# Two-layer hybrid transformer with FFN, latent attention and compressed sparse attention

A Trainium2 kernel in Tile, and a series of changes to it. Each change is traced through the code, then its result is given.

The kernel runs two layers of FFN, a mixer of two attention kinds, and a second FFN, with most fp32 products made of three matmuls (`mm3`) over a high part and a low part of each operand. `Stream` brings the weights in plan order: `load` fills a ring of three `raw` tiles by DMA, `pump` copies each to a `hi` tile on ScalarE, and `sub_lo` on VectorE writes the matching `lo` tile; `hi` and `lo` have four slots each, guarded by `live`. In the attention loop `run_units` sets `hold`, so subtractions wait in `late` until `finish` emits them, after the scores of a step, in `values` or inside `get`. The steps listed in `FILL` and `BUILD` put gate, value, compression and projection work between scores, transposes and value products. Tile adds the semaphores and slot waits that follow from the order in which the code emits the instructions.

## The inputs

The reference program's inputs, by name, type and shape:

~~~text
x: float32 [1, 512, 1024]
ln_f1_g: float32 [2, 1024]
ln_f1_b: float32 [2, 1024]
ffn1_wg: float32 [2, 1024, 2816]
ffn1_wu: float32 [2, 1024, 2816]
ffn1_wd: float32 [2, 2816, 1024]
w_in: float32 [2, 1024, 3768]
q_norm_g: float32 [2, 256]
w_uq: float32 [2, 256, 768]
kv_norm_g: float32 [2, 128]
w_ukv: float32 [2, 128, 1024]
cmp_pe_k: float32 [2, 32, 64]
cmp_k_w1: float32 [2, 2048, 128]
cmp_k_b1: float32 [2, 128]
cmp_k_w2: float32 [2, 128, 64]
cmp_pe_v: float32 [2, 32, 64]
cmp_v_w1: float32 [2, 2048, 128]
cmp_v_b1: float32 [2, 128]
cmp_v_w2: float32 [2, 128, 64]
w_proj_mla: float32 [2, 512, 1024]
w_proj_nsa: float32 [2, 512, 1024]
w_out: float32 [2, 1024, 1024]
ln_mix_g: float32 [2, 1024]
ln_mix_b: float32 [2, 1024]
ffn2_wg: float32 [2, 1024, 2816]
ffn2_wu: float32 [2, 1024, 2816]
ffn2_wd: float32 [2, 2816, 1024]
ln_f2_g: float32 [2, 1024]
ln_f2_b: float32 [2, 1024]
~~~

## The kernel

This version passes the check below. Parts that the changes do not touch are left out, as marked.

~~~python
from contextlib import ExitStack
import numpy as np
import concourse.bass as bass
import concourse.tile as tile
from concourse import mybir
from concourse._compat import with_exitstack
F32 = mybir.dt.float32
F32R = mybir.dt.float32r
BF16 = mybir.dt.bfloat16
AF = mybir.ActivationFunctionType
ALU = mybir.AluOpType
AX = mybir.AxisListType
D = 1024
T = 512
L = 2
FF = 2816
NF = FF // 128
KB = D // 128
TB = T // 128
ALPHA = (2 * L) ** 0.25
LN_EPS = 1e-5
RMS_EPS = 1e-6
NEG = -1e30
COL_A = 0
COL_B = 416
COL_C = 928
COL_D = 1312
COL_GM = 1720
COL_GN = 2744
RAW_RING = 3
HI_RING = 4
LOOK = 2
NSLAB = 54
LOOK_TAIL = 5
LOOK_HEAD = 4
STEP_SPLITS = 1
TAIL = {NF: 5, KB: 4}
FILL = {u: [] for u in range(-1, 25)}
BUILD = {u: [] for u in range(25)}
def _fill():
    def put(u, *names):
        FILL[u].extend(names)
    take = iter([f"m{m}{h}" for m in range(4, KB) for h in "ab"] + [f"n{m}{h}" for m in range(KB) for h in "ab"])
    put(-1, "keys")
    put(11, "c2")
    put(12, "ct0")
    for i in range(4):
        put(i, f"v{i}")
    for u, n in zip(range(4, 24), (2, 2, 2, 2, 1, 1, 1, 1, 1, 1, 1, 1, 1, 1, 1, 1, 1, 1, 1, 1)):
        put(u, *[next(take) for _ in range(n)])
        if u >= 9 and u % 2:
            put(u, f"p{(u - 9) // 2}")
    put(4, "cb0")
    put(5, "qt00", "qt01", "cb1")
    put(6, "qt02", "qt03", "kt00", "kt01", "cw00")
    put(7, "kt02", "kt03", "cw01")
    put(8, "cw10", "ch0")
    put(9, "cw11")
    put(10, "ch1", "cg")
    put(11, "cs0")
    put(14, "qt10", "qt11", "qt12", "qt13")
    put(15, "kt10", "kt11", "kt12", "kt13")
    put(18, "cs1")
    put(19, "ct1")
    def build(u, *names):
        BUILD[u].extend(names)
    build(2, "cl0")
    build(3, "ql0", "kl0", "cl1")
    build(4, "qb0", "vl0")
    build(5, "kb0", "cx0")
    build(6, "cx1")
    build(7, "w0")
    build(12, "ql1", "kl1", "vl1")
    build(13, "qb1")
    build(14, "kb1")
    build(16, "w1")
    for u in range(9, 25, 2):
        build(u - 1, f"pl{(u - 9) // 2}")
_fill()
CST = {}
def _cst_layout():
    off = 0
    for name, n in (("ident", 128), ("mask", 128), ("cmask", 128), ("blk", 128), ("kcc", 128), ("kss", 128),
                    ("qcc", 128), ("qss", 128), ("ncc", 64), ("nss", 64), ("rowv", 1), ("mhalf", 8)):
        CST[name] = (off, n)
        off += n
    return off
NCST = _cst_layout()
def stat_chunk(name, l, c0):
    return [(name, l, k, c0, c0 + 128) for k in range(KB)]
def tok_chunks(l, c0, c1):
    return [[("w_in", l, 2 * c + j, c0, c1) for j in range(2)] for c in range(KB // 2)]
def uq_chunk(l, half):
    return [("w_uq", l, k, half * 384, half * 384 + 384) for k in range(2)]
def ukv_chunk(l):
    return [("w_ukv", l, 0, 0, 1024)]
def w1_chunk(l, kind, jh):
    return [("cmp_k_w1" if kind == 0 else "cmp_v_w1", l, 8 * jh + j, 0, 128) for j in range(8)]
def w2_chunk(l):
    return [("cmp_k_w2", l, 0, 0, 64), ("cmp_k_w2", l, 0, 0, 64), ("cmp_v_w2", l, 0, 0, 64)]
def proj_chunk(l, name, m):
    return [(name, l, k, c * 128, c * 128 + 128) for c in (m, m + 1) for k in range(4)]
def down_chunk(name, l, dh, i):
    return [(name, l, 2 * i + j, dh * 512, dh * 512 + 512) for j in range(2)]
def gate_chunk(l, which, m):
    return stat_chunk("w_in", l, (COL_GM if which == "m" else COL_GN) + m * 128)
def layer_plan(l):
    p = []
    def add(c, tail=False):
        p.append((c, tail))
    def down(name, nkb):
        n = nkb // 2
        for dh in range(2):
            for i in range(n):
                add(down_chunk(name, l, dh, i), dh == 1 and i >= n - TAIL[nkb])
    def ffn(n):
        for fi in range(NF):
            add(stat_chunk(n + "_wg", l, fi * 128))
            add(stat_chunk(n + "_wu", l, fi * 128))
        down(n + "_wd", NF)
    def tok(c0, c1):
        for c in tok_chunks(l, c0, c1):
            add(c)
# ... lines 124 to 131 left out
    for names in FILL.values():
        for n in names:
            if n == "keys":
                tok(COL_C, COL_D)
            elif n == "v0":
                tok(COL_D, COL_GM)
            elif n[0] in "mn" and n[-1] == "a":
                add(gate_chunk(l, n[0], int(n[1])))
            elif n[:2] == "cw":
                add(w1_chunk(l, int(n[2]), int(n[3])))
            elif n == "c2":
                add(w2_chunk(l))
            elif n[0] == "p" and n[1] in "0246":
                add(proj_chunk(l, "w_proj_mla", int(n[1])))
    for m in range(0, KB, 2):
        add(proj_chunk(l, "w_proj_nsa", m))
    down("w_out", KB)
    ffn("ffn2")
    return p
def full_plan():
    return [c for l in range(L) for c in layer_plan(l)]
def width(chunk):
    return sum(c[4] - c[3] for c in chunk)
@with_exitstack
def hybrid_kernel(ctx: ExitStack, tc: tile.TileContext, x, wflat, lnp, rmsg, small, cst, out):
    nc = tc.nc
    const = ctx.enter_context(tc.tile_pool(name="const", bufs=1))
    rings = ctx.enter_context(tc.tile_pool(name="rings", bufs=1))
    slabs = ctx.enter_context(tc.tile_pool(name="slabs", bufs=NSLAB))
    work = ctx.enter_context(tc.tile_pool(name="work", bufs=2))
    psum = ctx.enter_context(tc.tile_pool(name="psum", bufs=8, space=bass.MemoryType.PSUM))
    dram = ctx.enter_context(tc.tile_pool(name="dram", bufs=1, space=bass.MemoryType.DRAM))
    def slab(name, dt=F32):
        return slabs.tile([128, 512], dt, tag="slab", name=name)
    def bank(name):
        return psum.tile([128, 512], F32, tag="bank", name=name)
    def f(ap):
        return ap.bitcast(F32)
    tt = nc.vector.tensor_tensor
    stt = nc.vector.scalar_tensor_tensor
    act = nc.scalar.activation
    mm = nc.tensor.matmul
    def sub_lo(o, src, hi):
        tt(out=o, in0=src, in1=f(hi), op=ALU.subtract)
    def mm3(o, lh, ll, rh, rl, start, stop):
        mm(o, lh, rh, start=start, stop=False)
        mm(o, lh, rl, start=False, stop=False)
        mm(o, ll, rh, start=False, stop=stop)
    class Chunk:
        def __init__(self, hi, lo, w):
            self.hi, self.lo, self.w = hi, lo, w
        def h(self, a, b):
            return self.hi[a // self.w][:, a % self.w:a % self.w + b - a]
        def l(self, a, b):
            return self.lo[a // self.w][:, a % self.w:a % self.w + b - a]
    class Stream:
        def __init__(self):
            self.plan = full_plan()
            self.n_dma = self.n_split = self.n_low = self.n_got = self.live = 0
            self.off = 0
            self.hold = False
            self.late = []
            self.look = LOOK
            self.most = len(self.plan)
            self.raw = {}
            self.parts = {}
        def load(self):
            while self.n_dma < len(self.plan) and self.n_dma < self.n_low + RAW_RING:
                i = self.n_dma
                n = width(self.plan[i][0])
                t = rings.tile([128, 1024], F32, tag="raw", bufs=RAW_RING, name=f"raw{i}")
                nc.sync.dma_start(
                    out=t[:, 0:n],
                    in_=wflat[self.off:self.off + 128 * n].rearrange("(p n) -> p n", p=128))
                self.off += 128 * n
                self.raw[i] = t
                self.n_dma += 1
        def finish(self):
            for a in self.late:
                sub_lo(*a)
            self.late = []
            self.n_low = self.n_split
            self.load()
        def ahead(self, look, most=HI_RING):
            self.look, self.most = look, self.n_split + most
            self.pump()
            self.look, self.most = LOOK, len(self.plan)
        def pump(self):
            self.load()
            while self.n_split < min(self.n_dma, self.most):
                i = self.n_split
                chunk, tail = self.plan[i]
                look = LOOK_TAIL if tail else LOOK_HEAD if self.n_got and self.plan[self.n_got - 1][1] else self.look
                if i >= self.n_got + look or (not tail and self.live >= HI_RING):
                    break
                n = width(chunk)
                if tail:
                    w = 512
                    hi = [slab(f"whi{i}", F32R) for _ in range(2)]
                    lo = [slab(f"wlo{i}", F32R) for _ in range(2)]
                else:
                    w = 1024
                    hi = [rings.tile([128, w], F32R, tag="hi", bufs=HI_RING, name=f"hi{i}")]
                    lo = [rings.tile([128, w], F32R, tag="lo", bufs=HI_RING, name=f"lo{i}")]
                    self.live += 1
                r = self.raw.pop(i)
                for j in range(0, n, w):
                    e = min(w, n - j)
                    act(out=hi[j // w][:, 0:e], in_=r[:, j:j + e], func=AF.Copy)
                    self.late.append((lo[j // w][:, 0:e], r[:, j:j + e], hi[j // w][:, 0:e]))
                self.parts[i] = Chunk(hi, lo, w)
                self.n_split += 1
                if not self.hold:
                    self.finish()
        def get(self, chunk):
            i = self.n_got
            assert self.plan[i][0] == chunk, (i, self.plan[i], chunk)
            self.n_got += 1
            if not self.hold or i not in self.parts:
                self.pump()
            self.finish()
            return self.parts.pop(i)
        def done(self):
            self.live -= 1
            if not self.hold:
                self.pump()
    W = Stream()
    ct = const.tile([128, NCST], F32, name="ct")
    def cs(name):
        o, n = CST[name]
        return ct[:, o:o + n]
    ident = cs("ident")
    idb = const.tile([128, 128], BF16, name="idb")
    maskb = const.tile([128, 128], BF16, name="maskb")
    cmaskb = const.tile([128, TB, 1, 32], BF16, name="cmaskb")
    xTh = const.tile([128, KB, T], F32R, name="xTh")
    xTl = const.tile([128, KB, T], F32R, name="xTl")
    spill = [dram.tile([128, D], F32, name=f"spill{tb}") for tb in range(TB)]
    xt = {}
    pend = []
    def transpose_x(tb):
        for q in range(2):
            b = bank("xtp")
            for j in range(4):
                nc.tensor.transpose(b[:, j * 128:(j + 1) * 128], xt[tb, q][:, j * 128:(j + 1) * 128], ident)
            bv = b.rearrange("p (k t) -> p k t", k=4)
            h = xTh[:, q * 4:q * 4 + 4, tb * 128:(tb + 1) * 128]
            act(out=h, in_=bv, func=AF.Copy)
            sub_lo(xTl[:, q * 4:q * 4 + 4, tb * 128:(tb + 1) * 128], bv, h)
    def stat_mms(o, ch, c0, c1, kbs, start, stop):
        kbs = list(kbs)
        for k in kbs:
            mm3(o[:, c0:c1], ch.h(k * 128, k * 128 + 128), ch.l(k * 128, k * 128 + 128),
                xTh[:, k, c0:c1], xTl[:, k, c0:c1], start and k == kbs[0], stop and k == kbs[-1])
    def head_tiles(chunks, name):
        chs = [W.get(c) for c in chunks]
        bs = [bank(f"{name}{i}") for i in range(len(chs))]
        for b, ch in zip(bs, chs):
            stat_mms(b, ch, 0, 256, range(KB), True, True)
        while pend:
            pend.pop(0)()
        for b, ch in zip(bs, chs):
            stat_mms(b, ch, 256, 512, range(KB), True, True)
            W.done()
        return bs
    def ln_load(idx, l):
        gb = []
        for w in range(2):
            for q in range(2):
                t = slab(f"gb{w}{q}")
                nc.sync.dma_start(out=t, in_=lnp[idx, w, l:l + 1, q * 512:(q + 1) * 512].to_broadcast([128, 512]))
                gb.append(t)
        return gb
    def residual(tb, q, ps, c, st):
        r = xt[tb, q]
        stt(out=r, in0=r, scalar=float(c), in1=ps, op0=ALU.mult, op1=ALU.add)
        nc.vector.bn_stats(out=st[:, q, :], in_=r)
    def ln_block(tb, st, eps, gb):
        mv = work.tile([128, 2], F32, tag="mv", name="mv")
        nc.vector.bn_aggr(out=mv, in_=st)
        rs = work.tile([128, 1], F32, tag="rs", name="rs")
# ... lines 313 to 320 left out
    def down(lhs, nkb, wname, l, c, eps, ln_idx, last):
        st = {tb: work.tile([128, 2, 6], F32, tag=f"st{tb}", bufs=1, name="st") for tb in range(TB)}
        def mms(b, tb, i, ch):
            for j in range(2):
                kb = 2 * i + j
                lh, ll = lhs[kb]
                cols = slice(tb * 128, (tb + 1) * 128)
                mm3(b, lh[:, cols], ll[:, cols], ch.h(j * 512, j * 512 + 512), ch.l(j * 512, j * 512 + 512),
                    kb == 0, kb == nkb - 1)
# ... lines 330 to 347 left out
        def fin(tb):
            if last:
                for q in range(2):
                    nc.sync.dma_start(out=out[tb * 128:(tb + 1) * 128, q * 512:(q + 1) * 512], in_=xt[tb, q])
            else:
                transpose_x(tb)
# ... lines 354 to 362 left out
        else:
            pend.append(lambda: fin(TB - 1))
    def ffn(l, n, ln_idx, last):
        hT = []
        def act_part(fi, g, u):
# ... lines 368 to 373 left out
            act(out=h, in_=t, func=AF.Copy)
            sub_lo(lo, t, h)
            hT.append((h, lo))
        chunks = [[stat_chunk(n + w, l, fi * 128) for w in ("_wg", "_wu")] for fi in range(NF)]
        heads = head_tiles(chunks[0] + chunks[1], "ffh")
        act_part(0, *heads[0:2])
        act_part(1, *heads[2:4])
        for fi in range(2, NF):
            gu = []
            for c in chunks[fi]:
                gu.append(bank("gu"))
                stat_mms(gu[-1], W.get(c), 0, T, range(KB), True, True)
                W.done()
            act_part(fi, *gu)
        down(hT, NF, n + "_wd", l, 4 * ALPHA, 16 * LN_EPS, ln_idx, last)
    def rope(dst, src, cc, ss, nh, rot):
        h = rot // 2
        a = work.tile([128, 8, 32], F32, tag="ra", name="ra")[:, 0:nh, 0:rot]
        b = work.tile([128, 8, 32], F32, tag="rb", name="rb")[:, 0:nh, 0:rot]
        tt(out=a, in0=src, in1=cc.to_broadcast([128, nh, rot]), op=ALU.mult)
        tt(out=b[:, :, 0:h], in0=src[:, :, h:rot], in1=ss[:, :, 0:h].to_broadcast([128, nh, h]), op=ALU.mult)
        tt(out=b[:, :, h:rot], in0=src[:, :, 0:h], in1=ss[:, :, h:rot].to_broadcast([128, nh, h]), op=ALU.mult)
        tt(out=dst, in0=a, in1=b, op=ALU.add)
    def table(name, tb, rot):
        return cs(name)[:, tb * rot:(tb + 1) * rot].rearrange("p (o r) -> p o r", o=1)
    BANKS = ((2, 0), (3,), (1,))
    SC = {3: (1, 0), 2: (0, 0), 0: (0, 384), 1: (2, 0)}
    PT = {0: (0, 0), 1: (1, 0), 2: (2, 0), 3: (1, 384)}
    class Unit:
        def __init__(self, passes, v, gate=None, prep=None, post_pv=None, o=None, first=True, last=True):
            self.passes, self.v, self.gate, self.prep = passes, v, gate, prep
            self.post_pv, self.o = post_pv, o
            self.first, self.last = first, last
        def scores(self):
            ps = [bank(f"sc{i}") for i in range(3)]
            self.P = [slab(f"P{i}") for i in range(3)]
            pp = self.passes()
            self.nm = work.tile([128, TB], F32, tag="nm", bufs=3, name="nm")
            self.l = work.tile([128, TB], F32, tag="l", bufs=3, name="l")
            for b, qbs in enumerate(BANKS):
                for qb in qbs:
                    off = SC[qb][1]
                    n = (qb + 1) * 128
                    for i, (a, k) in enumerate(pp):
                        mm(ps[b][:, off:off + n], a[:, qb * 128:(qb + 1) * 128], k[:, 0:n], start=i == 0, stop=False)
                    mm(ps[b][:, off + n - 128:off + n], idb, maskb, start=False, stop=True)
                for qb in qbs:
                    off = SC[qb][1]
                    n = (qb + 1) * 128
                    o = ps[b][:, off:off + n]
                    nc.vector.tensor_reduce(out=self.nm[:, qb:qb + 1], in_=o, axis=AX.X, op=ALU.max, negate=True)
                    act(out=self.P[b][:, off:off + n], in_=o, func=AF.Exp, bias=self.nm[:, qb:qb + 1], scale=1.0,
                        accum_out=self.l[:, qb:qb + 1])
        def normalise(self):
            nc.vector.reciprocal(out=self.l, in_=self.l)
            if self.gate is not None:
                tt(out=self.l, in0=self.l, in1=self.gate, op=ALU.mult)
            for qb in (2, 0, 3, 1):
                b, off = SC[qb]
                p = self.P[b][:, off:off + (qb + 1) * 128]
                nc.vector.tensor_scalar(out=p, in0=p, scalar1=self.l[:, qb:qb + 1], scalar2=None, op0=ALU.mult)
        def transpose(self):
            ps = [bank(f"pt{i}") for i in range(3)]
            for kb in (0, 1, 3, 2):
                b, off = PT[kb]
                for qb in range(kb, TB):
                    sb, so = SC[qb]
                    nc.tensor.transpose(ps[b][:, off + (qb - kb) * 128:off + (qb - kb + 1) * 128],
                                        self.P[sb][:, so + kb * 128:so + (kb + 1) * 128], ident)
            self.ph = [slab(f"ph{i}", F32R) for i in range(3)]
            self.pl = [slab(f"pl{i}", F32R) for i in range(3)]
            for b in range(3):
                n = 256 if b == 2 else 512
                act(out=self.ph[b][:, 0:n], in_=ps[b][:, 0:n], func=AF.Copy)
                sub_lo(self.pl[b][:, 0:n], ps[b][:, 0:n], self.ph[b][:, 0:n])
        def pv(self):
            o = self.o()
            for kb in range(TB):
                b, off = PT[kb]
                n = T - kb * 128
                vh, vl = self.v(kb)
                mm3(o[:, kb * 128:T], vh, vl, self.ph[b][:, off:off + n], self.pl[b][:, off:off + n],
                    self.first and kb == 0, self.last and kb == TB - 1)
            if self.post_pv:
                self.post_pv()
    def run_units(units, fill):
        n = len(units)
        for i in range(n + 1):
            if i:
                units[i - 1].transpose()
            else:
                units[0].prep()
                fill(FILL[-1])
                W.ahead(HI_RING)
                W.hold = True
            if i < n:
                units[i].scores()
                W.finish()
                units[i].normalise()
            fill(FILL[i])
            if i + 1 < n and units[i + 1].prep:
                units[i + 1].prep()
            fill(BUILD[i])
            if i:
                units[i - 1].pv()
            W.ahead(HI_RING, STEP_SPLITS)
        W.hold = False
    def mixer(l):
        sp_g = {(w, m): dram.tile([128, T], F32, name=f"sg{l}{w}{m}") for w in "mn" for m in range(KB)}
        sp_y = [dram.tile([128, T], F32, name=f"sy{l}{m}") for m in range(KB)]
        sp_q = dram.tile([128, TB, 512], F32, name=f"sq{l}")
        sp_k = dram.tile([128, 3, TB, 128], F32, name=f"sk{l}")
        sp_v = dram.tile([128, 3, TB, 128], F32, name=f"sv{l}")
        def gate_evac(b, w, m):
            t = slab("gt")
            act(out=t, in_=b, func=AF.Tanh, scale=0.5)
            nc.gpsimd.dma_start(out=sp_g[w, m], in_=t)
        sm = work.tile([128, 34], F32, tag="sm", bufs=1, name="sm")
        nc.sync.dma_start(out=sm, in_=small[l])
        gq = work.tile([128, 384], F32, tag="gq", bufs=1, name="gq")
        nc.sync.dma_start(out=gq, in_=rmsg[l:l + 1, :].to_broadcast([128, 384]))
        bs = head_tiles([gate_chunk(l, "m", m) for m in range(4)], "gmh")
        for tb in range(TB):
            for q in range(2):
                nc.gpsimd.dma_start(out=spill[tb][:, q * 512:(q + 1) * 512], in_=xt[tb, q])
                del xt[tb, q]
        for m, b in enumerate(bs):
            gate_evac(b, "m", m)
        def tok_mms(b, tb, ch, i, n):
            for j in range(2):
                k = 2 * i + j
                cols = slice(tb * 128, (tb + 1) * 128)
                mm3(b[:, 0:n], xTh[:, k, cols], xTl[:, k, cols], ch.h(j * n, (j + 1) * n),
                    ch.l(j * n, (j + 1) * n), k == 0, k == KB - 1)
        def tok_all(c0, c1, name, mid=None):
            bks = [bank(f"{name}{tb}") for tb in range(TB)]
            for i, c in enumerate(tok_chunks(l, c0, c1)):
                ch = W.get(c)
                for tb in range(TB):
                    tok_mms(bks[tb], tb, ch, i, c1 - c0)
                W.done()
                if mid and i == 2:
                    mid()
            return bks
        ba = tok_all(COL_A, COL_B, "pa")
        ss = work.tile([128, 2, TB], F32, tag="ss", name="ss")
        junk = slab("junk")
        for tb in range(TB):
            act(out=junk[:, 0:256], in_=ba[tb][:, 0:256], func=AF.Square, accum_out=ss[:, 0, tb:tb + 1])
            act(out=junk[:, 256:384], in_=ba[tb][:, 256:384], func=AF.Square, accum_out=ss[:, 1, tb:tb + 1])
        nc.vector.tensor_scalar(out=ss[:, 0, :], in0=ss[:, 0, :], scalar1=1.0 / 256, scalar2=RMS_EPS,
                                op0=ALU.mult, op1=ALU.add)
        nc.vector.tensor_scalar(out=ss[:, 1, :], in0=ss[:, 1, :], scalar1=1.0 / 128, scalar2=RMS_EPS,
# ... lines 527 to 529 left out
        kpe = work.tile([128, TB, 32], F32, tag="kpe", bufs=1, name="kpe")
        cn = []
        for tb in range(TB):
# ... lines 533 to 537 left out
            rope(kpe[:, tb:tb + 1, :], ba[tb][:, 384:416].rearrange("p (o r) -> p o r", o=1),
                 table("kcc", tb, 32), table("kss", tb, 32), 1, 32)
            cn.append(t)
        cT = []
        def latents():
            for r in range(3):
                b = bank(f"cT{r}")
                for tb in range(TB):
                    nc.tensor.transpose(b[:, tb * 128:(tb + 1) * 128], cn[tb][:, r * 128:(r + 1) * 128], ident)
                h, lo = slab(f"cTh{r}", F32R), slab(f"cTl{r}", F32R)
                act(out=h, in_=b, func=AF.Copy)
                sub_lo(lo, b, h)
                cT.append((h, lo))
        bb = tok_all(COL_B, COL_C, "pb", latents)
        for tb in range(TB):
# ... lines 553 to 593 left out
        def keys():
            bc = tok_all(COL_C, COL_D, "pc")
            for tb in range(TB):
                t = slab(f"nk{tb}")
                act(out=t[:, 0:384], in_=bc[tb][:, 0:384], func=AF.Copy)
                v = t[:, 0:384].rearrange("p (h d) -> p h d", h=6)[:, :, 0:16]
                rope(v, v, table("ncc", tb, 16), table("nss", tb, 16), 6, 16)
                nc.gpsimd.dma_start(out=sp_k[:, :, tb, :], in_=t[:, 0:384].rearrange("p (a c) -> p a c", a=3))
        steps["keys"] = keys
        oS = {"M": [], "N": []}
        def evac_o(b, w):
            h, lo = slab("oh", F32R), slab("ol", F32R)
            act(out=h, in_=b, func=AF.Copy)
            sub_lo(lo, b, h)
            oS[w].append((h, lo))
        def project(b, ch, half, w):
            for k in range(4):
                a = (half * 4 + k) * 128
                mm3(b, ch.h(a, a + 128), ch.l(a, a + 128), oS[w][k][0], oS[w][k][1], k == 0, k == 3)
# ... lines 613 to 624 left out
        def proj_load(m):
            pl[m] = slab("gl")
            nc.gpsimd.dma_start(out=pl[m], in_=sp_g["m", m])
# ... lines 628 to 630 left out
        def mla_half(half):
            units = []
            ob = {}
            for hh in range(4):
                qk = {}
                def prep(hh=hh, qk=qk):
                    if half and hh == 0:
                        for tb in range(TB):
                            pads(VP, half, tb, vt[tb // 2][:, (tb % 2) * 256:(tb % 2) * 256 + 256])
                    for nm, src in (("q", mq), ("k", mk)):
                        b = bank(f"{nm}T")
                        for tb in range(TB):
                            nc.tensor.transpose(b[0:96, tb * 128:(tb + 1) * 128],
                                                src[half, tb][:, hh * 96:(hh + 1) * 96], ident)
                        h, lo = slab(f"{nm}Th", F32R), slab(f"{nm}Tl", F32R)
                        act(out=h[0:96, :], in_=b[0:96, :], func=AF.Copy)
                        sub_lo(lo[0:96, :], b[0:96, :], h[0:96, :])
                        qk[nm] = (h[0:96, :], lo[0:96, :])
                def passes(qk=qk):
                    (qh, ql), (kh, kl) = qk["q"], qk["k"]
                    return [(qh, kh), (qh, kl), (ql, kh)]
                def v(kb, hh=hh):
                    c0 = hh * 128 - (64 if hh % 2 else 0)
                    return VP[half, kb][0][:, c0:c0 + 128], VP[half, kb][1][:, c0:c0 + 128]
                def o(hh=hh):
                    if hh % 2 == 0:
                        ob[hh // 2] = bank("om")
                    return ob[hh // 2]
                def post(hh=hh):
                    if hh % 2:
                        evac_o(ob[hh // 2], "M")
                units.append(Unit(passes, v, prep=prep, post_pv=post, o=o, first=hh % 2 == 0, last=hh % 2 == 1))
            return units
        def gate_steps(w, m):
            s = {}
            def a():
                s["b"] = bank("gf")
                s["c"] = W.get(gate_chunk(l, w, m))
                stat_mms(s["b"], s["c"], 0, T, range(4), True, False)
            def b():
                stat_mms(s["b"], s["c"], 0, T, range(4, 8), False, True)
                W.done()
                gate_evac(s["b"], w, m)
            steps[f"{w}{m}a"], steps[f"{w}{m}b"] = a, b
        for w in "mn":
            for m in range(KB):
                gate_steps(w, m)
        gat = work.tile([128, TB, 24], F32, tag="gat", bufs=1, name="gat")
        g0 = work.tile([128, TB, 8], F32, tag="g0", bufs=1, name="g0")
        vch = []
        def values(tb):
            if tb == 0:
                vch.extend(W.get(c) for c in tok_chunks(l, COL_D, COL_GM))
            b = bank("pd")
            for i in range(KB // 2):
                tok_mms(b, tb, vch[i], i, COL_GM - COL_D)
                if tb == TB - 1:
                    W.done()
            if tb == TB - 1:
                W.ahead(HI_RING, 2)
                W.finish()
            t = slab(f"nv{tb}")
            act(out=t[:, 0:384], in_=b[:, 0:384], func=AF.Copy)
            act(out=gat[:, tb, :], in_=b[:, 384:408], func=AF.Tanh, scale=0.5)
            nc.gpsimd.dma_start(out=sp_v[:, :, tb, :], in_=t[:, 0:384].rearrange("p (a c) -> p a c", a=3))
            if tb == TB - 1:
                nc.vector.tensor_scalar(out=gat, in0=gat, scalar1=0.5, scalar2=0.5, op0=ALU.mult, op1=ALU.add)
                nc.vector.tensor_copy(out=g0, in_=gat.rearrange("p t (h b) -> p t h b", b=3)[:, :, :, 0])
                nc.vector.tensor_scalar(out=g0[:, 0, :], in0=g0[:, 0, :], scalar1=cs("rowv"), scalar2=None,
                                        op0=ALU.mult)
        for tb in range(TB):
            steps[f"v{tb}"] = lambda tb=tb: values(tb)
        kch = work.tile([128, 64], F32R, tag="kch", bufs=1, name="kch")
        kcl = work.tile([128, 64], F32R, tag="kcl", bufs=1, name="kcl")
        hk = work.tile([128, 2, 64], F32R, tag="hk", bufs=1, name="hk")
        hv = work.tile([128, 2, 2, 4, 32], F32R, tag="hv", bufs=1, name="hv")
        z = work.tile([128, 2, 64], F32, tag="z", bufs=1, name="z")
        pb = work.tile([128, 2], F32, tag="pb", bufs=1, name="pb")
        VC = {}
        dups, blks, hs = {}, {}, {}
        def c_load(kind):
            src = (sp_k, sp_v)[kind]
            for j in range(2):
                t = slab(f"lc{kind}{j}")
                tv = t.rearrange("p (t g u d) -> p t g u d", t=2, g=2, u=2)
                for u in range(2):
                    nc.sync.dma_start(out=tv[:, :, :, u, :],
                                      in_=src[:, 0, 2 * j:2 * j + 2, :].rearrange("p t (g d) -> p t g d", g=2))
                dups[kind, j] = t
        def c_blk(kind):
            for jh in range(2):
                t = slab(f"blk{kind}{jh}")
                blks[kind, jh] = t
                pe = sm[:, kind * 16 + jh * 8:kind * 16 + jh * 8 + 8].rearrange("p (j o) -> p j o", o=1)
                act(out=t.rearrange("p (j g c) -> p j g c", j=8, g=2)[:, :, :, 31], in_=pe.to_broadcast([128, 8, 2]),
                    func=AF.Copy)
            for g in range(2):
                b = bank("cd")
                for tb in range(TB):
                    c0 = (tb % 2) * 256 + g * 128
                    nc.tensor.transpose(b[:, tb * 128:(tb + 1) * 128], dups[kind, tb // 2][:, c0:c0 + 128], ident)
                src = b.rearrange("p (c s) -> p s c", s=16)
                for jh in range(2):
                    tv = blks[kind, jh].rearrange("p (j c) -> p j c", j=8)
                    for p in range(2):
                        rows = slice(p * 64, p * 64 + 64)
                        act(out=tv[rows, :, g * 32:g * 32 + 31], in_=src[rows, p:16:2, jh:jh + 31], func=AF.Copy)
        def c_split(kind):
            for jh in range(2):
                t = blks[kind, jh]
                h, lo = slab(f"bh{kind}{jh}", F32R), slab(f"bl{kind}{jh}", F32R)
                act(out=h, in_=t, func=AF.Copy)
                sub_lo(lo, t, h)
                blks[kind, jh] = (h, lo)
        def c_w1(kind, jh):
# ... lines 746 to 750 left out
            for j in range(8):
                mm3(b[0:64, 0:128], h[:, j * 64:(j + 1) * 64], lo[:, j * 64:(j + 1) * 64],
                    ch.h(j * 128, j * 128 + 128), ch.l(j * 128, j * 128 + 128),
                    jh == 0 and j == 0, jh == 1 and j == 7)
            W.done()
            if jh == 1:
                hs[kind] = work.tile([128, 128], F32, tag="hs", bufs=2, name="hs")
                act(out=hs[kind][0:64, :], in_=b[0:64, 0:128], func=AF.Copy)
        def c_hidden(kind):
            b2 = bank("hidT")
            nc.tensor.transpose(b2[:, 0:64], hs[kind][0:64, :], ident[0:64, 0:64])
            nc.vector.tensor_scalar(out=pb[:, kind:kind + 1], in0=b2[:, 31:32], scalar1=sm[:, 32 + kind:33 + kind],
                                    scalar2=None, op0=ALU.add)
            act(out=z[:, kind, :], in_=b2[:, 0:64], func=AF.Identity, bias=pb[:, kind:kind + 1], scale=1.0)
        def c_gelu():
            w = work.tile([128, 2, 64], F32, tag="zw", bufs=1, name="zw")
# ... lines 767 to 778 left out
        def c_w2():
# ... lines 780 to 782 left out
            act(out=kch, in_=b[:, 0:64], func=AF.Copy)
            sub_lo(kcl, b[:, 0:64], kch)
            for g in range(2):
                b = bank("vc")
                hg = [hv[:, i, g].rearrange("p a c -> p (a c)") for i in range(2)]
                mm3(b[:, 0:64], hg[0], hg[1], ch.h(128, 192), ch.l(128, 192), True, True)
                vf = work.tile([128, 2, 64], F32, tag="vf", bufs=1, name="vf")
                tt(out=vf, in0=b[:, 0:64].rearrange("p (o d) -> p o d", o=1).to_broadcast([128, 2, 64]),
                   in1=cs("blk").rearrange("p (a d) -> p a d", a=2), op=ALU.mult)
                h = work.tile([128, 128], F32R, tag=f"VCh{g}", bufs=1, name="VCh")
                lo = work.tile([128, 128], F32R, tag=f"VCl{g}", bufs=1, name="VCl")
                vff = vf.rearrange("p a d -> p (a d)")
                act(out=h, in_=vff, func=AF.Copy)
                sub_lo(lo, vff, h)
                VC[g] = (h, lo)
            W.done()
# ... lines 799 to 807 left out
        def group(g):
            ld, qs, KT, VN, PC = {}, {}, {}, {}, {}
            def q_load():
                for j in range(2):
                    t = slab(f"lq{j}")
                    nc.sync.dma_start(out=t.rearrange("p (t c) -> p t c", t=2),
                                        in_=sp_q[:, 2 * j:2 * j + 2, g * 256:(g + 1) * 256])
                    ld["q", j] = t
            def q_build():
                for tb in range(TB):
                    s = slab("qst", F32R)
                    sv = s.rearrange("p (h e) -> p h e", h=4)
                    src = ld["q", tb // 2][:, (tb % 2) * 256:(tb % 2) * 256 + 256].rearrange("p (h d) -> p h d", h=4)
                    act(out=sv[:, :, 0:64], in_=src, func=AF.Copy)
                    sub_lo(sv[:, :, 64:128], src, sv[:, :, 0:64])
                    ld["qs", tb] = s
            def q_tr(hh):
                b = bank("qsT")
                for tb in range(TB):
                    nc.tensor.transpose(b[:, tb * 128:(tb + 1) * 128],
                                        f(ld["qs", tb])[:, hh * 128:(hh + 1) * 128], ident)
                t = slab(f"qs{hh}", F32R)
                act(out=t, in_=b, func=AF.Copy)
                qs[hh] = t
            def k_load():
                t = slab("lk")
                nc.sync.dma_start(out=t.rearrange("p (t c) -> p t c", t=TB),
                                  in_=sp_k[:, 1 + g, :, :])
                ld["k"] = t
            def k_build():
                for j in range(2):
# ... lines 839 to 842 left out
                    act(out=hv_[:, :, :, 0, :], in_=src, func=AF.Copy)
                    sub_lo(lv_[:, :, :, 0, :], src, hv_[:, :, :, 0, :])
                    act(out=hv_[:, :, :, 1, :], in_=src, func=AF.Copy)
                    act(out=lv_[:, :, :, 1, :], in_=f(lv_[:, :, :, 0, :]), func=AF.Copy)
# ... lines 847 to 857 left out
            def v_load():
                t = slab("lv")
                nc.sync.dma_start(out=t.rearrange("p (t c) -> p t c", t=TB),
                                    in_=sp_v[:, 1 + g, :, :])
                ld["v"] = t
            def v_build():
                for kb in range(TB):
# ... lines 865 to 870 left out
                    act(out=hv_[:, :, 1, :], in_=src, func=AF.Copy)
                    sub_lo(lv_[:, :, 1, :], src, hv_[:, :, 1, :])
                    VN[kb] = (h, lo)
            def c_scores():
                b = bank("cs")
                mm(b, idb, cmaskb.to_broadcast([128, TB, 4, 32]), start=True, stop=False)
                for qb in range(TB):
                    for hh in range(4):
# ... lines 879 to 881 left out
                        mm(b[:, c0:c0 + 32], q, kcl[:, g * 32:g * 32 + 32], start=False,
                           stop=qb == TB - 1 and hh == 3)
                bv = b.rearrange("p (a c) -> p a c", c=32)
                nm = work.tile([128, 16, 1], F32, tag="cnm", name="cnm")
                cl = work.tile([128, 16, 1], F32, tag="ccl", name="ccl")
# ... lines 887 to 897 left out
            def c_tr():
                bt = bank("ct")
                p = PC["p"]
                for qb in range(TB):
                    nc.tensor.transpose(bt[:, qb * 128:(qb + 1) * 128], p[:, qb * 128:(qb + 1) * 128], ident)
                h, lo = slab("pch", F32R), slab("pcl", F32R)
                act(out=h, in_=bt, func=AF.Copy)
                sub_lo(lo, bt, h)
                PC["h"], PC["l"] = h, lo
            steps[f"ql{g}"], steps[f"kl{g}"], steps[f"vl{g}"] = q_load, k_load, v_load
# ... lines 908 to 914 left out
            for hh in range(4):
                for y in range(2):
                    def passes(hh=hh, y=y):
                        return [(qs[hh], KT[y, 0]), (qs[hh], KT[y, 1])]
                    def v(kb, hh=hh, y=y):
                        c0 = y * 192 + (0 if hh % 2 else 64)
                        return VN[kb][0][:, c0:c0 + 128], VN[kb][1][:, c0:c0 + 128]
                    def o(hh=hh, y=y):
                        if hh % 2 == 0 and y == 0:
                            ob[hh // 2] = bank("on")
                        return ob[hh // 2]
                    def post(hh=hh, y=y):
                        if hh % 2 and y:
                            r = slice((hh - 1) * 32, (hh - 1) * 32 + 64)
                            h, lo = VC[g]
                            mm3(ob[hh // 2], h[r, :], lo[r, :], PC["h"][r, :], PC["l"][r, :], False, True)
                            evac_o(ob[hh // 2], "N")
                    gv = gat[:, :, (g * 4 + hh) * 3 + 1 + y]
                    units.append(Unit(passes, v, gate=gv, post_pv=post, o=o, first=hh % 2 == 0 and y == 0, last=False))
            return units
        def fill(names):
            for n in names:
                steps[n]()
# ... lines 938 to 945 left out
        def y_load(m):
            if m < KB:
                yl[m] = slab("ym"), slab("tn")
                nc.gpsimd.dma_start(out=yl[m][0], in_=sp_y[m])
                nc.gpsimd.dma_start(out=yl[m][1], in_=sp_g["n", m])
        for m in range(4):
            y_load(m)
        for m in range(KB):
# ... lines 954 to 964 left out
            act(out=h, in_=ym, func=AF.Copy)
            sub_lo(lo, ym, h)
            ys.append((h, lo))
        down(ys, KB, "w_out", l, 2 * ALPHA, 4 * LN_EPS, 1, False)
    def pads(VP, half, tb, src):
        h, lo = slab(f"vph{tb}", F32R), slab(f"vpl{tb}", F32R)
        hv = h.rearrange("p (h e) -> p h e", h=4)
        lv = lo.rearrange("p (h e) -> p h e", h=4)
        s = src.rearrange("p (h d) -> p h d", h=4)
        nc.gpsimd.memset(f(hv[:, :, 64:128]), 0.0)
        nc.gpsimd.memset(f(lv[:, :, 64:128]), 0.0)
        act(out=hv[:, :, 0:64], in_=s, func=AF.Copy)
        sub_lo(lv[:, :, 0:64], s, hv[:, :, 0:64])
        VP[half, tb] = (h, lo)
    with tc.manual_schedule():
# ... lines 980 to 990 left out
        for tb in range(TB):
            if tb < TB - 1:
                transpose_x(tb)
            else:
                pend.append(lambda: transpose_x(TB - 1))
        for l in range(L):
            ffn(l, "ffn1", 0, False)
# ... lines 998 to 1001 left out
    def put(name, a):
        o, n = CST[name]
        c[:, o:o + n] = np.asarray(a, np.float32).reshape(128, n)
# ... lines 1005 to 1011 left out
    def tables(rot):
        inv = np.float32(1.0) / np.power(np.float32(500000.0), np.arange(0, rot, 2, dtype=np.float32) / np.float32(rot))
        ang = np.arange(T, dtype=np.float32)[:, None] * inv[None, :].astype(np.float32)
        co, si = np.cos(ang.astype(np.float64)), np.sin(ang.astype(np.float64))
        a = np.concatenate([co, co], -1).reshape(TB, 128, rot).transpose(1, 0, 2)
        b = np.concatenate([-si, si], -1).reshape(TB, 128, rot).transpose(1, 0, 2)
        return a, b
# ... lines 1019 to 1029 left out
def _layout(inputs):
# ... lines 1031 to 1041 left out
    mats["w_ukv"] = a["w_ukv"][:, :, np.concatenate([ukv[:, 0].ravel(), ukv[:, 1].ravel()])]
    plan = full_plan()
    w = np.empty(sum(width(c) for c, _ in plan) * 128, np.float32)
    off = 0
    for c, _ in plan:
        n = width(c)
        blk = w[off:off + 128 * n].reshape(128, n)
# ... lines 1049 to 1058 left out
def kernel(**inputs):
# ... lines 1060 to 1063 left out
    for name, a in _layout(inputs).items():
        a = np.ascontiguousarray(a)
        arrays[f"in_{name}_dram"] = a
        args[name] = nc.dram_tensor(f"in_{name}_dram", a.shape, mybir.dt.from_np(a.dtype), kind="ExternalInput").ap()
    args["out"] = nc.dram_tensor("out_0_dram", (T, D), F32, kind="ExternalOutput").ap()
# ... lines 1069 to 1073 left out
~~~

## The check

Each version is built for the chip and then run in the instruction-level simulator with its race detector on. The run must end, and the outputs must be finite and agree with the reference within bounds. A version can fail by a data race (a PSUM bank conflict among them), a semaphore race, a deadlock, NaN or inf, wrong values, a read of memory that it has not written, or a refusal by the build. The simulator fills memory that was never written with NaN and refuses most reads of bytes that still belong to an earlier tile. Tile gives a tile its slot at its first write; tiles of one tag take their slots in the order in which the code first writes them, while other ready work may be reordered; a deadlock over slots is found when the kernel is built.

## Change 1, to the kernel above

~~~diff
--- before.py
+++ after.py
@@ -33,7 +33,6 @@
 NSLAB = 54
 LOOK_TAIL = 5
 LOOK_HEAD = 4
-STEP_SPLITS = 1
 TAIL = {NF: 5, KB: 4}
 FILL = {u: [] for u in range(-1, 25)}
 BUILD = {u: [] for u in range(25)}
@@ -192,11 +191,10 @@
             self.hold = False
             self.late = []
             self.look = LOOK
-            self.most = len(self.plan)
             self.raw = {}
             self.parts = {}
         def load(self):
-            while self.n_dma < len(self.plan) and self.n_dma < self.n_low + RAW_RING:
+            while self.n_dma < len(self.plan) and self.n_dma < self.n_split + RAW_RING:
                 i = self.n_dma
                 n = width(self.plan[i][0])
                 t = rings.tile([128, 1024], F32, tag="raw", bufs=RAW_RING, name=f"raw{i}")
@@ -212,13 +210,13 @@
             self.late = []
             self.n_low = self.n_split
             self.load()
-        def ahead(self, look, most=HI_RING):
-            self.look, self.most = look, self.n_split + most
+        def ahead(self, look):
+            self.look = look
             self.pump()
-            self.look, self.most = LOOK, len(self.plan)
+            self.look = LOOK
         def pump(self):
             self.load()
-            while self.n_split < min(self.n_dma, self.most):
+            while self.n_split < self.n_dma:
                 i = self.n_split
                 chunk, tail = self.plan[i]
                 look = LOOK_TAIL if tail else LOOK_HEAD if self.n_got and self.plan[self.n_got - 1][1] else self.look
@@ -238,11 +236,10 @@
                 for j in range(0, n, w):
                     e = min(w, n - j)
                     act(out=hi[j // w][:, 0:e], in_=r[:, j:j + e], func=AF.Copy)
-                    self.late.append((lo[j // w][:, 0:e], r[:, j:j + e], hi[j // w][:, 0:e]))
+                    sub_lo(lo[j // w][:, 0:e], r[:, j:j + e], hi[j // w][:, 0:e])
                 self.parts[i] = Chunk(hi, lo, w)
                 self.n_split += 1
-                if not self.hold:
-                    self.finish()
+                self.load()
         def get(self, chunk):
             i = self.n_got
             assert self.plan[i][0] == chunk, (i, self.plan[i], chunk)
@@ -476,7 +473,6 @@
             fill(BUILD[i])
             if i:
                 units[i - 1].pv()
-            W.ahead(HI_RING, STEP_SPLITS)
         W.hold = False
     def mixer(l):
         sp_g = {(w, m): dram.tile([128, T], F32, name=f"sg{l}{w}{m}") for w in "mn" for m in range(KB)}
@@ -686,9 +682,6 @@
                 tok_mms(b, tb, vch[i], i, COL_GM - COL_D)
                 if tb == TB - 1:
                     W.done()
-            if tb == TB - 1:
-                W.ahead(HI_RING, 2)
-                W.finish()
             t = slab(f"nv{tb}")
             act(out=t[:, 0:384], in_=b[:, 0:384], func=AF.Copy)
             act(out=gat[:, tb, :], in_=b[:, 384:408], func=AF.Tanh, scale=0.5)
~~~

Each chunk's `sub_lo` is now emitted right after its `act` copy, `load` is bounded by `n_split`, and the `W.ahead` calls after each step and in `values` are removed. Two things are to be checked: whether both reads of a `raw` tile are emitted before `load` reuses its slot, and whether `pump` inside `get` always puts the requested chunk in `parts` within the `live` limit under `hold`.

In `pump`, the `act` copy and `sub_lo` both read `r` inside the piece loop; `self.n_split += 1` and `self.load()` come after that loop. `load` writes tile i+3, the next user of tile i's slot, only once `n_split` is at least i+1. Both reads of tile i are then already emitted, and the refill waits only on earlier instructions.

Under `hold`, `get` pumps when chunk i is missing. Splits go in plan order, so `n_split` is i and `n_dma` reaches i+3; `n_got` is i+1, so the look test does not stop the split. That leaves `live`. The four chunks of `v0` fill it from step 0, no request comes in steps 1 and 2, and `values(3)` calls `W.done()` four times before `m4a` asks.

Later, everything split before chunk i has been taken, so `live` counts only earlier chunks not yet done. No `done` call moves, and the kernel above split chunk i only with fewer than four such chunks, so the split goes through. `late` stays empty, which leaves `finish` nothing to emit.

Verdict: it passes the check.

Result: the version passed the check.

## Change 2, on top of change 1

~~~diff
--- before.py
+++ after.py
@@ -194,7 +194,7 @@
             self.raw = {}
             self.parts = {}
         def load(self):
-            while self.n_dma < len(self.plan) and self.n_dma < self.n_split + RAW_RING:
+            while self.n_dma < len(self.plan) and self.n_dma < self.n_low + RAW_RING:
                 i = self.n_dma
                 n = width(self.plan[i][0])
                 t = rings.tile([128, 1024], F32, tag="raw", bufs=RAW_RING, name=f"raw{i}")
@@ -236,10 +236,11 @@
                 for j in range(0, n, w):
                     e = min(w, n - j)
                     act(out=hi[j // w][:, 0:e], in_=r[:, j:j + e], func=AF.Copy)
-                    sub_lo(lo[j // w][:, 0:e], r[:, j:j + e], hi[j // w][:, 0:e])
+                    self.late.append((lo[j // w][:, 0:e], r[:, j:j + e], hi[j // w][:, 0:e]))
                 self.parts[i] = Chunk(hi, lo, w)
                 self.n_split += 1
-                self.load()
+                if not self.hold:
+                    self.finish()
         def get(self, chunk):
             i = self.n_got
             assert self.plan[i][0] == chunk, (i, self.plan[i], chunk)
@@ -465,7 +466,7 @@
                 W.hold = True
             if i < n:
                 units[i].scores()
-                W.finish()
+                W.ahead(LOOK)
                 units[i].normalise()
             fill(FILL[i])
             if i + 1 < n and units[i + 1].prep:
@@ -473,6 +474,7 @@
             fill(BUILD[i])
             if i:
                 units[i - 1].pv()
+            W.ahead(HI_RING)
         W.hold = False
     def mixer(l):
         sp_g = {(w, m): dram.tile([128, T], F32, name=f"sg{l}{w}{m}") for w in "mn" for m in range(KB)}
@@ -682,6 +684,8 @@
                 tok_mms(b, tb, vch[i], i, COL_GM - COL_D)
                 if tb == TB - 1:
                     W.done()
+                    W.ahead(HI_RING)
+                    W.finish()
             t = slab(f"nv{tb}")
             act(out=t[:, 0:384], in_=b[:, 0:384], func=AF.Copy)
             act(out=gat[:, tb, :], in_=b[:, 384:408], func=AF.Tanh, scale=0.5)
~~~

Subtractions go back into `late` under `hold`, `load` is bounded by `n_low`, and `W.ahead` runs after `scores`, after each step and inside the last `values` loop. Two things are to be checked: whether each `late` subtraction is emitted before its `lo` is read and its `raw` slot refilled, and whether splits inside the `values` loop take only `hi` and `lo` slots whose matmuls are already emitted.

Under `hold` the subtractions wait in `late`, but `get` still calls `self.finish()` before `return self.parts.pop(i)`, so the `sub_lo` of every chunk split so far precedes the `mm3` that reads it. Replacing `W.finish()` by `W.ahead(LOOK)` leaves them queued until the next `finish`, in `get` or in `values`. `finish` sets `n_low` after emitting the queue, and `load` writes tile i+3 only when `n_low` exceeds i, so both reads of tile i stand ahead of the refill. The bound cannot starve a request: if chunk i is missing, `n_split` is i, the previous `get` set `n_low` to i, and `load` supplies i to i+2.

In `values(3)`, `tok_mms(b, tb, vch[i], i, COL_GM - COL_D)` is the last use of `vch[i]`; token blocks 0 to 2 came in steps 0 to 2. `W.done()` then takes `live` from 4 to 3, `W.ahead(HI_RING)` splits one chunk, and `live` at 4 stops it. The four chunks split lie below `n_got` + 4. Each takes a slot whose matmuls are already emitted, and those matmuls need no later split.

Verdict: it passes the check.

Result: the version passed the check.

## Change 3, on top of change 1

~~~diff
--- before.py
+++ after.py
@@ -186,7 +186,7 @@
     class Stream:
         def __init__(self):
             self.plan = full_plan()
-            self.n_dma = self.n_split = self.n_low = self.n_got = self.live = 0
+            self.n_dma = self.n_split = self.n_got = self.live = 0
             self.off = 0
             self.hold = False
             self.late = []
@@ -208,8 +208,6 @@
             for a in self.late:
                 sub_lo(*a)
             self.late = []
-            self.n_low = self.n_split
-            self.load()
         def ahead(self, look):
             self.look = look
             self.pump()
@@ -236,7 +234,9 @@
                 for j in range(0, n, w):
                     e = min(w, n - j)
                     act(out=hi[j // w][:, 0:e], in_=r[:, j:j + e], func=AF.Copy)
-                    sub_lo(lo[j // w][:, 0:e], r[:, j:j + e], hi[j // w][:, 0:e])
+                    self.late.append((lo[j // w][:, 0:e], r[:, j:j + e], hi[j // w][:, 0:e]))
+                    if not self.hold:
+                        self.finish()
                 self.parts[i] = Chunk(hi, lo, w)
                 self.n_split += 1
                 self.load()
@@ -473,6 +473,7 @@
             fill(BUILD[i])
             if i:
                 units[i - 1].pv()
+            W.ahead(HI_RING)
         W.hold = False
     def mixer(l):
         sp_g = {(w, m): dram.tile([128, T], F32, name=f"sg{l}{w}{m}") for w in "mn" for m in range(KB)}
~~~

Subtractions are queued in `late` under `hold`, `finish` only emits them, `load` stays bounded by `n_split`, and `W.ahead(HI_RING)` ends each step. Two things are to be checked: whether a `raw` tile's queued `sub_lo` is emitted before `load` writes the next tile of its slot, and whether every chunk split by the step-end `ahead` has its `lo` written before `mm3` reads it.

When `hold` is set, the four chunks of `v0` are split and the `raw` tiles of the next three, `m4`, `m5` and `m6`, fill all three slots. `live` is 4 until the four `W.done()` calls of `values(3)`. At the end of step 3, `W.ahead(HI_RING)` copies the `hi` of `m4`, queues its subtraction and counts it in `n_split`; `self.load()` then emits the DMA into the `raw` tile of `cw00`. `m5`, `m6` and `cw00` are split in the same call, so ScalarE gets a copy that reads this new tile.

That DMA needs a slot, and the first to free is `m4`'s, after its `sub_lo`. `W.finish()` emits it after `units[4].scores()`, behind `units[3].transpose()`. There `sub_lo` reads `self.ph`, whose `act` copy stands on ScalarE behind the copy of `cw00`, which waits for the DMA. `with tc.manual_schedule():` around the kernel's code keeps the written order on each engine, and the Trainium skill's page "PSUM — Partial Sum Buffer" calls ScalarE and VectorE queues strict FIFO, so the circle is closed.

The second place is in order: `finish` in `get` precedes `parts.pop`. The build fails at the first place.

Verdict: it deadlocks.

Result: the version deadlocked.

~~~text
DeadlockException: Deadlock detected!
Tile raw92_4177 (needed by I-4178, InstDMACopy from kernel.py::201) is waiting for a slot of tag 'raw' of pool 'rings' (bufs=3); all of that tag's slots are held by raw89_3602, raw90_3668, raw91_3674.
If the tiles on a line above must be live at the same time, raise bufs= for their tag or give some of them another tag.
  line 1063, in kernel: with tile.TileContext(nc) as tc:
~~~

## Change 4, on top of change 1

~~~diff
--- before.py
+++ after.py
@@ -186,7 +186,7 @@
     class Stream:
         def __init__(self):
             self.plan = full_plan()
-            self.n_dma = self.n_split = self.n_low = self.n_got = self.live = 0
+            self.n_dma = self.n_split = self.n_got = self.live = 0
             self.off = 0
             self.hold = False
             self.late = []
@@ -236,7 +236,9 @@
                 for j in range(0, n, w):
                     e = min(w, n - j)
                     act(out=hi[j // w][:, 0:e], in_=r[:, j:j + e], func=AF.Copy)
-                    sub_lo(lo[j // w][:, 0:e], r[:, j:j + e], hi[j // w][:, 0:e])
+                    self.late.append((lo[j // w][:, 0:e], r[:, j:j + e], hi[j // w][:, 0:e]))
+                    if not self.hold:
+                        self.finish()
                 self.parts[i] = Chunk(hi, lo, w)
                 self.n_split += 1
                 self.load()
@@ -473,6 +475,7 @@
             fill(BUILD[i])
             if i:
                 units[i - 1].pv()
+            W.ahead(HI_RING)
         W.hold = False
     def mixer(l):
         sp_g = {(w, m): dram.tile([128, T], F32, name=f"sg{l}{w}{m}") for w in "mn" for m in range(KB)}
~~~

Subtractions are queued in `late` under `hold`, a step-end `W.ahead(HI_RING)` is added, and `finish`, which still calls `load`, also runs inside the piece loop of `pump`. Two things are to be checked: whether `load`, bounded by `n_split`, refills a `raw` slot only after its queued `sub_lo` is emitted, and whether `finish` is right when called before `n_split` counts the current chunk.

`load` admits a tile while `n_dma < self.n_split + RAW_RING`, and `n_split` advances when the subtraction is only queued. Entering `hold`, the `raw` slots contain `m4`, `m5` and `m6`. `live` is 4 until `values(3)` releases the four value chunks, so the first queued splits come from `W.ahead(HI_RING)` at the end of step 3. Splitting `m4` makes `self.load()` emit the DMA for `cw00`, a fourth tile on three slots. With look 4 and `live` 3, the same call then splits `cw00`, putting an `act` that reads that tile on ScalarE.

Slots free only through the queued `sub_lo` of `m4`, `m5` and `m6`, emitted by `W.finish()` after the scores of step 4. On VectorE they follow the `self.pl` subtractions of `units[3].transpose()`; those need `self.ph` copies that follow the `cw00` copy on ScalarE; that copy needs the DMA, and the DMA needs a slot. Both engines take their queues in order, so nothing moves.

`finish` inside the piece loop is harmless: with `n_split` still at i, `load` stops at tile i+2, whose slot belonged to tile i-1, by then fully read.

Verdict: it deadlocks.

Result: the version deadlocked.

~~~text
DeadlockException: Deadlock detected!
Tile raw92_4177 (needed by I-4178, InstDMACopy from kernel.py::201) is waiting for a slot of tag 'raw' of pool 'rings' (bufs=3); all of that tag's slots are held by raw89_3602, raw90_3668, raw91_3674.
If the tiles on a line above must be live at the same time, raise bufs= for their tag or give some of them another tag.
  line 1065, in kernel: with tile.TileContext(nc) as tc:
~~~
